# A change to a kernel

A Trainium2 kernel in raw Bass. Each change is traced through the code before it is run; then its result is given, and at the end why.

## The inputs

From the reference program:

~~~python
D_MODEL = 1024
BATCH = 1
SEQ = 512
DEPTH = 1
GRID_W = 64
CTX_LEN = 256
RET_HEADS = 4
RET_DK = 128
RET_DV = 128
RET_CHUNK = 128
WIN_HEADS = 8
WIN_KV_HEADS = 2
WIN_HEAD_DIM = 64
WINDOW = 128
WIN_BLOCK = 128
NA_HEADS = 8
NA_HEAD_DIM = 64
NA_ROWS_MAX = 8
NA_COLS = 16
N_EXPERTS = 16
EXPERT_HIDDEN = 1024
CAPACITY_FACTOR = 2
N_BRANCHES = 3
N_MOD = 6
ROPE_BASE = 10000.0
EPS = 1e-6
NEG_INF = -1e30
RET_QK = RET_HEADS * RET_DK
RET_V = RET_HEADS * RET_DV
WIN_Q = WIN_HEADS * WIN_HEAD_DIM
WIN_KV = WIN_KV_HEADS * WIN_HEAD_DIM
NA_W = NA_HEADS * NA_HEAD_DIM
IN_SPLITS = (('q_r', RET_QK), ('k_r', RET_QK), ('v_r', RET_V), ('g_r', RET_V),
             ('q_w', WIN_Q), ('k_w', WIN_KV), ('v_w', WIN_KV),
             ('q_n', NA_W), ('k_n', NA_W), ('v_n', NA_W),
             ('gates', N_BRANCHES * D_MODEL))
IN_COLS = 2 * RET_QK + 2 * RET_V + WIN_Q + 2 * WIN_KV + 3 * NA_W + N_BRANCHES * D_MODEL
KV_NAMES = ('k_r', 'v_r', 'k_w', 'v_w', 'k_n', 'v_n')
def setup_inputs(seed=0):
    out = dict(first_inputs(seed))
    for name, value in second_inputs(seed + 1).items():
        if name != "x":
            out[name + "_2"] = value
    return out
def setup_inputs(seed=0):
    import zlib
    import numpy as np
    out = dict(_drawn_inputs(seed))
    spreads = {}
    factors = {'b_mod': 2.985,
     'g_mix': 7.649,
     'g_ffn': 7.759,
     'ret_gn': 8.0,
     'win_sink': 8.0,
     'na_rpb': 8.0,
     'mla_q_norm_2': 8.0,
     'mla_kv_norm_2': 6.026,
     'gla_af_b_2': 5.416,
     'gla_ab_b_2': 5.725,
     'pool_scale_2': 4.481,
     'gla_af_w2_2': 3.973,
     'gla_ab_w2_2': 3.941,
     'gla_norm_2': 4.794}
    for name, (base, spread) in spreads.items():
        noise = np.random.default_rng([zlib.crc32(name.encode()), seed]).standard_normal(out[name].shape)
        drawn = base * np.exp(spread * noise) if base else spread * noise
        out[name] = jnp.asarray(drawn.astype(out[name].dtype))
    for name, factor in factors.items():
        out[name] = (out[name] * factor).astype(out[name].dtype)
    return out
~~~

## The kernel

This version passes the check below. Parts that the changes do not touch are left out, as marked.

~~~python
import concourse.bass as bass
from concourse import mybir
from contextlib import ExitStack
import numpy as np
P = 128
D = 1024
KT = D // P
CTX, SEQ = 256, 512
TOK = CTX + SEQ
TT = TOK // P
EPS = 1e-6
NE, CAP, FF = 16, 64, 1024
PAIRS = NE // 2
# ... lines 14 to 25 left out
LAYERS = (0, 1)
# ... lines 27 to 31 left out
def stream_plan():
    def cols(w, lead, name, c0, n):
        return [((name, t), w, lead, None, np.arange(c0 + t * P, c0 + t * P + P)) for t in range(n)]
# ... lines 35 to 40 left out
    def mod2(l, b):
# ... lines 42 to 55 left out
        for b, w, rows in ((0, "w_ret", None), (1, "w_win", win_rows), (2, "w_na", None)):
# ... lines 57 to 126 left out
ARENA = 53184 - 2 * KT * TOK - NSLOT * UNIT - 4096 - NPAR - NCONST - 520
def constants():
# ... lines 129 to 143 left out
    flip = np.zeros((P, P), f)
# ... lines 145 to 172 left out
    for g, w in enumerate((2, 4, 8, 16)):
        for n, off in ((CTX, 0), (SEQ, CTX)):
            tt = np.arange(n)
# ... lines 176 to 184 left out
def program(nc, dram, scratch, out):
# ... lines 186 to 188 left out
    AXX = mybir.AxisListType.X
    plan = [p[0] for p in stream_plan()]
    rounds = padded_tiles(len(plan)) // (NSLOT * 2)
    with ExitStack() as ctx:
        def sbuf(name, cols):
            return ctx.enter_context(nc.sbuf_tensor(name, [P, cols], f32))
        with nc.sbuf_tensor("residual", [P, KT * TOK], f32) as R, nc.sbuf_tensor("hidden", [P, KT * TOK], f32) as H:
            R3, H3 = (a[:, :].rearrange("p (k t) -> p k t", k=KT) for a in (R, H))
        Hhi, Hlo = (ctx.enter_context(nc.sbuf_tensor(n, [P, KT * TOK], f32r))[:, :].rearrange("p (k t) -> p k t", k=KT)
# ... lines 198 to 207 left out
        with nc.sbuf_tensor("arena", [P, ARENA], f32) as arena:
            pass
        arena_parts = ctx.enter_context(nc.sbuf_tensor("arena_parts", [P, ARENA], f32r))
        small = sbuf("small", 520)
        psum = ctx.enter_context(nc.psum_tensor("psum", [P, 8 * 512], f32))
        sems = {}
        def sem(name):
            if name not in sems:
                sems[name] = ctx.enter_context(nc.semaphore(name))
            return sems[name]
        psum_free = [sem(f"psum_free{i}") for i in range(3)]
        loaded = [sem(f"weights_loaded{i}") for i in range(NSLOT)]
        psum_full = sem("psum_full")
        group_no = {}
        def cols(*name):
            g = group_no[name]
            return psum[:, (g % 3) * 1024:(g % 3) * 1024 + 1024]
# ... lines 225 to 230 left out
        def area(at, n):
            assert at + n <= ARENA, (at, n, ARENA)
            return arena[:, at:at + n]
        def split(ap, **kw):
            (k, v), = kw.items()
            return ap.rearrange(f"p ({k} n) -> p {k} n", **kw)
# ... lines 237 to 250 left out
        cond2 = split(small[:, 136:152], a=KT)
# ... lines 252 to 262 left out
        m16 = small[:, 352:356]
        s16 = small[:, 356:360]
        r16 = small[:, 360:364]
        top8 = small[:, 364:372]
        aff = split(small[:, 372:436], a=4)
        posn = split(small[:, 436:500], a=4)
# ... lines 269 to 272 left out
        class Eng:
# ... lines 274 to 276 left out
            def at(self, value, key):
                return value if self.it is None else self.it * self.per.get(key, 0) + value
            def next(self, name, n=1):
                self.seen[name] = self.seen.get(name, 0) + n
                return sem(name), self.at(self.seen[name], name)
            def upto(self, name, total):
                self.seen[name] = max(total, self.seen.get(name, 0))
                return sem(name), self.at(total, name)
            def sig(self, name, n=1):
                self.made[name] = self.made.get(name, 0) + n
                self.last = (sem(name), self.made[name], name)
                return sem(name), n
            def read(self, *name):
                g = group_no[name]
                self.last = (psum_free[g % 3], g // 3 + 1, "slot")
                return psum_free[g % 3], 1
            def own(self):
                s, v, key = self.last
                return s, self.at(v, key)
            def written(self, *name):
                return psum_full, self.at(group_no[name] + 1, "groups")
            def taken(self, *name):
                g = group_no[name]
                return psum_free[g % 3], self.at(g // 3 + 1, "slot")
            def begin(self, it, per):
                self.it, self.per, self.start = it, per, (dict(self.seen), dict(self.made))
            def end(self, turns):
                seen, made = self.start
# ... lines 305 to 356 left out
        def branch_whole(key, b, t):
            return branch_low(key, b, t, arena)
        def branch_high(key, b, t):
            n = TOK if key == ("l", 0) else SEQ
# ... lines 361 to 363 left out
            return arena_parts[:, at:at + n]
# ... lines 365 to 371 left out
        modB = [split(Pm("bmod2" + str(l)), a=24) for l in LAYERS]
        modRow = {("mod1", b): area(D * b if b < 2 else RET + 19200, D) for b in range(6)}
        modRow.update({(("mod2", 0), 0): area(WIN + 10496, D), (("mod2", 0), 1): area(AT2, D),
                       (("mod2", 0), 2): area(RET + 19200, D)})
        modRow.update({(("mod2", 1), b): area(D * b, D) for b in range(3)})
        nSq = split(area(ARENA - 4 * TOK, 3 * TOK), a=3)
        nRs = area(ARENA - TOK, TOK)
        def attn_area(at):
            return (split(area(at, 2 * TOK), a=2), split(area(at + 2 * TOK, 2 * TOK), a=2),
# ... lines 381 to 390 stand in the diff
        eWR = split(area(XP + 20480, 128), a=KT)
        eA = area(XP + 20608, 512)
        eW = split(area(XP + 21120, 1024), a=2)
        eM = area(XP + 22144, 512)
        eC = area(XP + 22656, 512)
# ... lines 396 to 442 left out
        def _(pe):
            E = Eng(pe, "pe")
            state = dict(g=0, tile=0, owed=0, ended=0, token=0)
            def group(*name):
                g = state["g"]
                group_no[name] = g
                state["g"] += 1
                if g >= 3:
                    pe.wait_ge(psum_free[g % 3], E.at(g // 3, "slot"))
                return psum[:, (g % 3) * 1024:(g % 3) * 1024 + 1024]
            def mm(o, lhsT, rhs, start, stop):
                return nc.tensor.matmul(o, lhsT, rhs, start=start, stop=stop)
            def flip(o, a):
                return nc.tensor.transpose(o, a, C("ident")[0:a.shape[0], 0:a.shape[0]])
            def refill(ins):
                if state["owed"]:
                    ins.then_inc(sem("weights_used"), state["owed"])
# ... lines 460 to 485 left out
            def weight_parts(*name):
# ... lines 487 to 489 left out
                pe.wait_ge(sem("tile_split"), i + 1)
                return parts[:, i % 2, 0, :], parts[:, i % 2, 1, :]
            def project_tile(tile, name, chunks, first=False, src=(Hhi, Hlo), ready="hidden_ready"):
                hi, lo = weight_parts(*tile)
                ps = group(*name)
                for k in range(KT):
                    if first:
                        pe.wait_ge(*E.next(ready))
# ... lines 498 to 506 left out
            def project_tokens(tiles, name):
                ps = [group(*name, p) for p in range(TT // 2)]
                for i, tile in enumerate(tiles):
# ... lines 510 to 521 left out
                    if i < len(tiles) - 1:
                        ins.then_inc(sem("token_tile_used"), 1)
                        state["token"] += 1
                        split_reader.append((sem("token_tile_used"), state["token"]))
# ... lines 526 to 528 left out
            def modulation_sums(name, b, c):
                ps = group(name, "row", b)
                for k in range(KT):
                    w = weights((name, b), k)
                    for g in range(4):
                        ins = mm(ps[32 * g:32 * g + 2, 0:256], c[:, k, :], w[:, g * 256:(g + 1) * 256],
                                 k == 0, k == KT - 1)
                        if g == 0:
                            refill(ins)
                    done()
                ins.then_inc(psum_full, 1)
# ... lines 540 to 613 left out
            def branch_product(key, b, g, hi, lo):
                ps = group("branch", key, b, g)
                for t in range(4):
                    y_hi, y_lo = branch_high(key, b, t), branch_low(key, b, t)
                    half = (384,) * 2 if y_hi.shape[1] == TOK else (512,)
# ... lines 619 to 645 left out
            def w_out(key, tiles, chunks):
                for f in range(KT):
                    project_tile(tiles(f), ("out", key, f), chunks, first=f == 0, src=(mHi, mLo),
                                 ready="merged_parts")
# ... lines 650 to 750 left out
            modulation_sums(("mod2", 0), 1, cond2)
# ... lines 752 to 758 left out
            modulation_turn(("mod2", 0), 1)
            def na_score(ps, t, hh, qi):
# ... lines 761 to 763 left out
                return [(ps[:, 0:512], q, k[:, CTX:TOK], True, False),
                        (ps[:, 0:512], C("flip"), nB[:, 2 * t + hh, a0 * 64:(a0 + 8) * 64], False, True),
                        (ps[:, 512:768], q, k[:, 0:CTX], True, True)]
            attention("na", na_score,
                      lambda t, hh, kt: nV[:, kt, (2 * t + hh) * 64:(2 * t + hh) * 64 + 64], attn_area(AT2))
            for n in ("win", "na"):
                pe.wait_ge(*E.taken("O", n, 3))
            pe.wait_ge(*E.next("retention_ready", 4))
# ... lines 772 to 796 stand in the diff
            for tt in range(4):
# ... lines 798 to 819 stand in the diff
                for k in range(KT):
                    for e in range(2):
                        w = weights((kind, j, e), k)
                        before(e, k)
                        for half in range(2):
                            ins = mm(ps[e * 64:e * 64 + 64, half * 512:(half + 1) * 512],
                                     src[:, k, e * 64:(e + 1) * 64], w[:, half * 512:(half + 1) * 512],
                                     k == 0, k == KT - 1)
                            if half == 0:
                                refill(ins)
                        done()
                        if (e, k) == (1, KT - 1):
                            ins.then_inc(psum_full, 1)
                        after(e, k)
# ... lines 834 to 878 stand in the diff
                ins.then_inc(psum_full, 1)
            assert state["owed"] == 1 and state["tile"] % 2 == 0, state
            assert state["ended"] == state["tile"]
# ... lines 882 to 888 stand in the diff
            state["g"] += 6 * (turns - 1)
            state["tile"] += 48 * (turns - 1)
            state["ended"] = state["tile"]
            pair("last", PAIRS - 1, PAIRS - 1, None)
            pe.wait_ge(*E.taken("last", "exp_down"))
            for q in range(4):
# ... lines 895 to 902 stand in the diff
                own = ALL if l == 0 else IMG
                statistics(("pre", l), range(TT))
                for t in range(2):
                    project_tile((("gq", l), t), ("gq", l, t), own, first=t == 0)
                for t in range(2):
# ... lines 908 to 912 left out
                for d in range(2):
                    for t in range(2):
                        ps = group("decay", l, d, t)
                        for ci, (c0, n) in enumerate(ALL):
                            ins = mm(ps[:, ci * 512:ci * 512 + n], w2[32 * d:32 * d + 16, t * P:(t + 1) * P],
# ... lines 918 to 920 left out
                for t in range(2):
                    if l == 0:
                        modulation_sums(("mod2", 1), t, cond2)
                    project_tile((("mq", l), t), ("mq", l, t), own)
                if l == 0:
                    modulation_sums(("mod2", 1), 2, cond2)
# ... lines 927 to 1052 left out
        def _(act):
# ... lines 1054 to 1104 left out
            def shift_in(mod, col, chunks, parted=True):
                for k in range(KT):
# ... lines 1107 to 1115 left out
                    act_(Hhi[:, k, :], H3[:, k, :], ACT.Copy).then_inc(*E.sig("hidden_high"))
            def evac(name, dst, chunks=None, n=None, func=ACT.Copy, rows=(0, P), ahead=False, **kw):
                if ahead:
                    high()
                act.wait_ge(*E.written(*name))
                ps = cols(*name)[rows[0]:rows[1], :]
                src = ps[:, 0:n] if chunks is None else bank_view(ps, chunks)
                act_(dst, src, func, **kw).then_inc(*E.read(*name))
            def attention(name, pw, sink=False, before=None):
# ... lines 1125 to 1127 left out
                def exps(i):
                    t, hh, qi = us[i]
                    L, _ = spans(name, qi)
                    col = (t % 2) * 8 + qi * 2 + hh
                    act.wait_ge(*E.next("negmax_ready"))
                    if sink:
                        h = t + 4 * hh
                        act_(esink[:, col:col + 1], negmax[:, col:col + 1], ACT.Exp,
                             bias=Pm("sink")[:, h:h + 1])
# ... lines 1137 to 1142 left out
                    act_(pP[:, i % 2, 0:L + CTX], ps[:, 512 - L:768], ACT.Exp,
                                bias=negmax[:, col:col + 1], accum_out=sums[:, col:col + 1]).then_inc(*E.read("S", name, i))
                exps(0)
                for i in range(len(us)):
                    if i + 1 < len(us):
                        exps(i + 1)
                    if i % 2:
# ... lines 1150 to 1154 left out
                        act_(pT[:, i % 2, 0:n], ps[:, 0:n], ACT.Copy).then_inc(*E.read("T", name, i))
            def gates(key, chunks):
# ... lines 1157 to 1175 left out
                for k in range(KT):
                    act_(mHi[:, k, v], mMG[:, k, v], ACT.Copy).then_inc(*E.sig("merged_high"))
            act.wait_ge(*E.next("params_loaded", 16))
            act_(cond.rearrange("p a b -> p (a b)"), Pm("cond"), ACT.Silu).then_inc(*E.sig("cond_ready"))
            act_(cond2.rearrange("p a b -> p (a b)"), Pm("cond2"), ACT.Silu).then_inc(*E.sig("cond2_ready"))
            act_(lt1, Pm("decay"), ACT.Abs).then_inc(*E.sig("act_step"))
            act.wait_ge(*E.own())
            act_(lt2, lt1, ACT.Exp, scale=-1.0).then_inc(*E.sig("act_step"))
            act.wait_ge(*E.own())
            act_(lt1, lt2, ACT.Ln, bias=1.0).then_inc(*E.sig("decay_ln"))
# ... lines 1186 to 1200 left out
            for h in range(4):
                act.wait_ge(*E.next("exponent_ready"))
                e = rE if h % 2 == 0 else YC[:, 0:DW]
                act_(e, e, ACT.Exp).then_inc(*E.sig("decay_ready"))
# ... lines 1205 to 1215 left out
            act_(tick[:, 0:1], C("eps"), ACT.Copy).then_inc(*E.sig("act_stage_done"))
# ... lines 1217 to 1226 left out
            act_(tick[:, 0:1], C("eps"), ACT.Copy).then_inc(*E.sig("act_stage_done"))
            for t in range(4):
# ... lines 1229 to 1231 left out
                act_(nQ[0:64, t, :], ps[0:64, 0:SEQ], ACT.Copy, scale=0.125)
                act_(nQb[64:128, t, :], ps[64:128, 0:SEQ], ACT.Copy, scale=0.125).then_inc(*E.read("q_n", t))
            for t in range(4):
                evac(("k_n", t), tok_view(nK[:, t, :], ALL), ALL, ahead=True)
            token_evac(("v_n",), nV)
            modulation_rows(("mod2", 0), 1)
# ... lines 1238 to 1242 left out
            act_(tick[:, 0:1], C("eps"), ACT.Copy).then_inc(*E.sig("act_stage_done"))
# ... lines 1244 to 1250 left out
                act.wait_ge(*E.next("residual_ready"))
                square(R3, k, img)
            root("ffn", pick_tokens(2, 4))
            shift_in(modA, 24, IMG, parted=False)
            act.wait_ge(*E.own())
# ... lines 1256 to 1283 stand in the diff
                own = ALL if l == 0 else IMG
                view = (lambda a: a) if l == 0 else img
                if l == 0:
                    act.wait_ge(*E.next("ctx2_loaded", 16))
                    squares(R3, before=lambda k: act.wait_ge(*E.next("residual_ready")))
# ... lines 1289 to 1294 left out
                shift_in(modB[l], 0, ALL)
                for t in range(2):
                    evac(("gq", l, t), tok_view(gQ[:, t, :], own), own, scale=0.125, ahead=True)
                for t in range(2):
                    evac(("gk", l, t), tok_view(gK[:, t, :], ALL), ALL, ahead=True)
                token_evac(("gv", l), gV)
                evac(("small", l), tok_view(gSM, ALL), ALL, ahead=True)
                for d in range(2):
                    for t in range(2):
                        act.wait_ge(*E.written("decay", l, d, t))
                        ps = cols("decay", l, d, t)
                        bias = Pm(("afb", "abb")[d] + str(l))[:, t:t + 1]
                        act_(tok_view(gT1[:, 2 * d + t, :], ALL), bank_view(ps, ALL), ACT.Abs, bias=bias)\
# ... lines 1308 to 1310 left out
                act_(flat, flat, ACT.Exp, scale=-1.0).then_inc(*E.sig("act_step"))
                act.wait_ge(*E.own())
                act_(flat, flat, ACT.Ln, bias=1.0).then_inc(*E.sig("gla_ln"))
# ... lines 1314 to 1317 left out
                last = gB.rearrange("p a (c n) -> p (a c) n", n=P)[:, :, P - 1:P]
# ... lines 1319 to 1326 left out
                act_(flat, flat, ACT.Exp, scale=1.0 / 16).then_inc(*E.sig("key_decays"))
# ... lines 1328 to 1340 left out
                for c in OWN_CHUNKS[l]:
# ... lines 1342 to 1347 left out
                    act_(y, src, ACT.Copy).then_inc(*E.read("Y", l, c))
# ... lines 1349 to 1358 left out
                act_(tick[:, 0:1], C("eps"), ACT.Copy).then_inc(*E.sig("act_stage_done"))
                act.wait_ge(*E.next("dve_stage_done"))
                act.wait_ge(*E.next("pool_stage_done"))
                act_(mKR[64:96, :], gSM[64:96, :], ACT.Copy).then_inc(*E.sig("rope_key_ready"))
# ... lines 1363 to 1380 left out
                act_(tick[:, 0:1], C("eps"), ACT.Copy).then_inc(*E.sig("act_stage_done"))
# ... lines 1382 to 1390 left out
                for g in range(4):
# ... lines 1392 to 1397 left out
                    if l == 0:
                        act_(pX[:, x0 + 8:x0 + 8 + CTX], ps[:, 0:CTX], ACT.Copy)
                        act_(pX[:, x0 + 280:x0 + 408], ps[:, CTX:384], ACT.Copy)
                        act_(pX[:, x0 + 408:x0 + 792], ps[:, 512:896], ACT.Copy).then_inc(*E.read("px", l, g))
                    else:
                        act_(pX[:, x0 + 280:x0 + 792], ps[:, 0:SEQ], ACT.Copy).then_inc(*E.read("px", l, g))
# ... lines 1404 to 1412 left out
        def _(dve):
            E = Eng(dve, "dve")
            V = nc.vector
            stt, tt_, ts_ = V.scalar_tensor_tensor, V.tensor_tensor, V.tensor_scalar
            def add_square(k, view=lambda a: a):
                dve.wait_ge(*E.next("squares_ready", 1 if k > 1 else 2))
                dve.wait_ge(*E.own())
                tt_(view(nRs), view(nRs), view(nSq[:, (k - 1) % 3, :]), ALU.add).then_inc(*E.sig("squares_added"))
# ... lines 1421 to 1472 left out
            def attention(name, pw, y, col0, sink=False):
# ... lines 1474 to 1476 left out
                def maxes(i):
                    t, hh, qi = us[i]
                    L, _ = spans(name, qi)
# ... lines 1480 to 1530 left out
            def merge(key, chunks):
# ... lines 1532 to 1536 left out
                for f in range(0, KT, 2):
                    for b in range(3):
                        for g in (f, f + 1):
# ... lines 1540 to 1548 left out
                            if b:
                                ins = tt_(o, o, to, ALU.add)
                                if b == 1:
                                    ins.then_inc(*E.sig("dve_step"))
# ... lines 1553 to 1556 left out
                for k in range(KT):
                    dve.wait_ge(*E.next("merged_high"))
                    tt_(mLo[:, k, v], mMG[:, k, v], mHi[:, k, v], ALU.subtract).then_inc(*E.sig("merged_parts"))
            def modulation_add(name, b, mod, bias):
                dve.wait_ge(*E.written(name, "column", b))
                ps = cols(name, "column", b)
                tt_(mod[:, 8 * b:8 * b + 8, :], split(ps[:, 0:16], a=8), split(Pm(bias)[:, 16 * b:16 * b + 16], a=8),
                    ALU.add).then_inc(*E.read(name, "column", b))
                dve.wait_ge(*E.taken(name, "column", b))
            def gained(gm, mod, gain):
                stt(gm, mod[:, 8:16, :], 1.0, split(Pm(gain), a=KT), ALU.add, ALU.mult).then_inc(*E.sig("dve_step"))
# ... lines 1568 to 1572 left out
            ts_(lt2, Pm("decay"), 0.0, None, ALU.min).then_inc(*E.sig("dve_step"))
            dve.wait_ge(*E.own())
            tt_(lg, lt2, lt1, ALU.subtract).then_inc(*E.sig("dve_step"))
            dve.wait_ge(*E.own())
            ts_(lg[:, 4:8], lg[:, 4:8], -1.0, None, ALU.mult).then_inc(*E.sig("dve_step"))
# ... lines 1578 to 1590 left out
            def exponents(h):
# ... lines 1592 to 1595 left out
                ts_(e, rDist, 0.0, lg[:, h:h + 1], ALU.max, ALU.mult).then_inc(*E.sig("dve_step"))
                dve.wait_ge(*E.own())
                tt_(e, e, x2, ALU.add).then_inc(*E.sig("exponent_ready"))
            exponents(0)
            for h in range(4):
# ... lines 1601 to 1608 left out
                ins.then_inc(*E.sig("dve_step"))
                dve.wait_ge(*E.own())
                for pr in range(3):
# ... lines 1612 to 1621 left out
                    ins.then_inc(*E.read("rS", h, pr))
                if h:
                    modulation_add("mod1", 1 + h, modA, "bmod")
            for h in range(4):
                dve.wait_ge(*E.written("rmean", h))
                ps = cols("rmean", h)
                stt(A3[:, h, :], ps[:, 0:512], -1.0 / P, A3[:, h, :], ALU.mult, ALU.add).then_inc(*E.read("rmean", h))
            modulation_add("mod1", 5, modA, "bmod")
            stt(gmF.rearrange("p (a b) -> p a b", b=1), modA[:, 32:40, 0:1], 1.0,
                       Pm("gffn").rearrange("p (a b) -> p a b", b=1), ALU.add, ALU.mult).then_inc(*E.sig("dve_step"))
# ... lines 1632 to 1635 left out
            ts_(by_head(var), by_head(ps[:, 0:4 * TT]), 1.0 / P, EPS, ALU.mult, ALU.add)\
                .then_inc(*E.read("stat", "ret"))
            dve.wait_ge(*E.next("std_ready"))
            V.reciprocal(by_head(rstd), by_head(rstd)).then_inc(*E.sig("rstd_ready"))
            for h in range(4):
                dve.wait_ge(*E.written("rstd", ("ret", h)))
                ps = cols("rstd", ("ret", h))
                stt(A3[:, h, :], A3[:, h, :], Pm("retgn")[:, h:h + 1], ps[:, 0:SEQ], ALU.mult, ALU.mult)\
                    .then_inc(*E.read("rstd", ("ret", h)))
                dve.wait_ge(*E.taken("rstd", ("ret", h)))
                dve.wait_ge(*E.taken("g_r", h))
                tt_(A3[:, h, :], A3[:, h, :], rSG[:, h, :], ALU.mult).then_inc(*E.sig("retention_ready"))
# ... lines 1648 to 1655 left out
            dve.wait_ge(sem("rotated"), E.made["rotated"])
            V.tensor_copy(wKb[64:128, :], wK[64:128, :]).then_inc(*E.sig("dve_step"))
# ... lines 1658 to 1665 left out
            modulation_add(("mod2", 0), 1, modB[0], "bmod20")
# ... lines 1667 to 1674 left out
            for f in range(KT):
                dve.wait_ge(*E.written("out", 0, f))
                ps = cols("out", 0, f)
                stt(R3[:, f, CTX:TOK], ps[:, 0:SEQ], modA[:, 16 + f, 0:1], R3[:, f, CTX:TOK],
                           ALU.mult, ALU.add).then_inc(*E.read("out", 0, f))
# ... lines 1680 to 1682 left out
                    add_square(f - 1, img)
            add_square(KT - 1, img)
            inverse_std("ffn", 2, 4, D)
            scale_in("ffn", lambda k, c: gmF[:, k:k + 1])
            dve.wait_ge(*E.own())
# ... lines 1688 to 1709 stand in the diff
                V.max(top8[0:NE, :], a).then_inc(*E.sig("dve_step"))
                dve.wait_ge(*E.own())
                V.match_replace(b, top8[0:NE, :], a, -1.0).then_inc(*E.sig("dve_step"))
                dve.wait_ge(*E.own())
            ts_(eM[0:NE, :], eW[0:NE, (CAP // 8) % 2, :], 0.0, None, ALU.is_lt).then_inc(*E.sig("dve_step"))
            dve.wait_ge(*E.own())
            V.memset(eA[0:NE, :], 1.0).then_inc(*E.sig("dve_step"))
            dve.wait_ge(*E.own())
            V.tensor_tensor_scan(eC[0:NE, :], eA[0:NE, :], eM[0:NE, :], 0.0, ALU.mult, ALU.add).then_inc(*E.sig("dve_step"))
            dve.wait_ge(*E.own())
# ... lines 1720 to 1737 stand in the diff
                                     ps[:, 0:1024]).then_inc(*E.read("PG", q))
            def tokens(*name):
# ... lines 1740 to 1748 stand in the diff
                dve.wait_ge(*E.own())
                V.tensor_copy(tick[:, 6:7], ps[:, 0:1]).then_inc(*E.read(*n))
            def pair(tag, following):
                for f in range(KT):
                    dve.wait_ge(*E.next("combine_product"))
                    stt(R3[:, f, CTX:TOK], psum[:, (6 + f % 2) * 512:(7 + f % 2) * 512], modA[:, 40 + f, 0:1],
                        R3[:, f, CTX:TOK], ALU.mult, ALU.add).then_inc(*E.sig("combined"))
                dve.wait_ge(*E.taken(tag, "exp_gate"))
                dve.wait_ge(*E.written(tag, "exp_up"))
                ps = cols(tag, "exp_up")
# ... lines 1759 to 1772 stand in the diff
            dve.wait_ge(*E.upto("combined", E.made["combined"]))
            for q in range(4):
                dve.wait_ge(*E.written("comb", q))
                ps = cols("comb", q)
                for i in range(2):
                    f = 2 * q + i
                    ins = stt(R3[:, f, CTX:TOK], ps[:, i * 512:(i + 1) * 512], modA[:, 40 + f, 0:1],
# ... lines 1780 to 1782 left out
                    else:
                        ins.then_inc(*E.read("comb", q))
# ... lines 1785 to 1791 left out
            inverse_std("final", 2, 4, D)
            dve.wait_ge(*E.written("rstd", "final"))
            ps = cols("rstd", "final")
            for k in range(KT):
                stt(R3[:, k, CTX:TOK], R3[:, k, CTX:TOK], Pm("gfinal")[:, k:k + 1], ps[:, CTX:TOK],
                    ALU.mult, ALU.mult).then_inc(*E.sig("residual_ready"))
            spread_done("final")
            for l in LAYERS:
                own = ALL if l == 0 else IMG
                view = (lambda a: a) if l == 0 else (lambda a: a[:, CTX:TOK])
                L = str(l)
                gained(gmB, modB[l], "pre" + L)
                tt_(pgB, modB[l][:, 16:24, :], split(Pm("post" + L), a=KT), ALU.mult).then_inc(*E.sig("dve_step"))
# ... lines 1805 to 1813 left out
                for d in range(2):
                    for t in range(2):
# ... lines 1816 to 1818 left out
                        bias = Pm(("afb", "abb")[d] + L)[:, t:t + 1]
                        ts_(tok_view(gLM[:, 2 * d + t, :], ALL), bank_view(ps, ALL), bias, 0.0,
                                   ALU.add, ALU.min).then_inc(*E.read("decay", l, d, t))
# ... lines 1822 to 1824 left out
                tt_(flat(gLM), flat(gLM), flat(gT1), ALU.subtract).then_inc(*E.sig("dve_step"))
# ... lines 1826 to 1837 left out
                tt_(gTc[:, 12:24, :], end(12, 24, P - 1), gBc[:, 12:24, :], ALU.subtract).then_inc(*E.sig("dve_step"))
                dve.wait_ge(*E.own())
                tt_(flat(gB[:, 2:4, :]), flat(gT1[:, 2:4, :]), flat(gLM[:, 2:4, :]), ALU.add).then_inc(*E.sig("dve_step"))
# ... lines 1841 to 1846 left out
                for d in range(2):
                    a = flat(gT1[:, 2 * d:2 * d + 2, :])
                    tt_(a, a, flat(gK), ALU.mult).then_inc(*E.sig("decayed_keys"))
# ... lines 1850 to 1852 left out
                for d, order in enumerate(SCAN):
                    for n, c in enumerate(order[:-1]):
# ... lines 1855 to 1864 left out
                        ins.then_inc(*E.read("U", l, d, c))
                        dve.wait_ge(*E.taken("U", l, d, c))
                def chunk_exponents(c):
# ... lines 1868 to 1878 left out
                    ins.then_inc(*E.sig("dve_step"))
# ... lines 1880 to 1883 left out
                def chunk_products(c):
# ... lines 1885 to 1887 left out
                    for d in range(2):
                        x = QI[:, 2 * d:2 * d + 2, :]
                        tt_(x, x, gQ[:, :, c * P:(c + 1) * P], ALU.mult)
                        for b in range(2):
                            rows = slice(64 * b, 64 * b + 64)
# ... lines 1893 to 1899 left out
                for i in range(2):
                    V.memset(gChunk(i)[3].rearrange("p a s b n -> p (a s b n)"), 0.0).then_inc(*E.sig("dve_step"))
# ... lines 1902 to 1946 left out
                V.tensor_copy(v, ps[:, q0:q0 + qn]).then_inc(*E.sig("dve_step"))
# ... lines 1948 to 2072 left out
            pool.dma_start(eWR, dram["router"]).then_inc(sem("router_loaded"), 16)
# ... lines 2074 to 2160 left out
    for i, (name, w, lead, rows, cols) in enumerate(plan):
# ... lines 2162 to 2222 left out
~~~

## The check

Each version is built for the chip and then run in the instruction-level simulator with its race detector on. The run must end, and the outputs must be finite and agree with the reference within bounds. A version can fail by a data race, a semaphore race, a deadlock, NaN or inf, wrong values, a read of memory that it has not written, or a refusal by the build. The simulator fills memory that was never written with NaN and refuses most reads of bytes that still belong to an earlier tile.

## Change 1, to the kernel above

~~~diff
--- before.py
+++ after.py
@@ -381,10 +381,14 @@
                     split(area(at + 4 * TOK, 1024), a=2))
         XP = 0
         eP = H3[:, :, :].rearrange("p k t -> p (k t)")[:, 0:4096].rearrange("p (t n) -> p t n", t=4)
-        eHT = split(area(XP, 4096), a=4)
-        ePG = split(area(XP + 4096, 4096), a=PAIRS)
-        eYE = area(XP + 8192, D)
-        ePg = split(area(XP + 16384, 4096), a=4)
+        eHot = Hlo[:, :, :].rearrange("p k t -> p (k t)")[:, 0:4096].rearrange("p (t n) -> p t n", t=4)
+        eHi, eLo = (split(arena_parts[:, at:at + 4096], a=4) for at in (XP, XP + 10240))
+        ePG = split(arena_parts[:, XP + 4096:XP + 8192], a=PAIRS)
+        eYhi, eYlo = arena_parts[:, XP + 8192:XP + 9216], arena_parts[:, XP + 9216:XP + 10240]
+        eXT = area(XP + 14336, 1024)
+        eGate, eGateNext = area(XP + 15360, 1), area(XP + 15361, 1)
+        eSel = split(arena_parts[:, XP + 15872:XP + 16384], a=4)
+        eSelf = split(area(XP + 15872, 512), a=4)
         eXE = split(area(XP + 16384, 1024), a=KT)
         eSG, eHID = area(XP + 17408, 1024), area(XP + 18432, 1024)
         eHF = split(area(XP + 19456, 1024), a=KT)
@@ -772,25 +776,30 @@
             merge(0, IMG, [split(Y, a=4) for Y in (YA, YB, YC)], (), src0=CTX)
             w_out(0, lambda f: ("w_out", f), IMG)
             statistics("ffn", range(2, TT))
-            pe.wait_ge(*E.next("ffn_hidden_ready", KT))
-            for tt in range(4):
+            pe.wait_ge(*E.next("router_loaded", 16))
+            ps = [group("router", n) for n in range(2)]
+            for k in range(KT):
+                pe.wait_ge(*E.next("ffn_hidden_ready"))
+                for tt in range(4):
+                    at = (tt % 2) * 512
+                    ins = mm(ps[tt // 2][:, at:at + NE], H3[:, k, CTX + tt * P:CTX + (tt + 1) * P], eWR[:, k, :],
+                             k == 0, k == KT - 1)
+                    if k == KT - 1 and tt % 2:
+                        ins.then_inc(psum_full, 1)
+            def hidden_turn(tt):
                 ps = group("HT", tt)
                 for k in range(KT):
                     ins = flip(ps[:, k * P:(k + 1) * P], H3[:, k, CTX + tt * P:CTX + (tt + 1) * P])
                 ins.then_inc(psum_full, 1)
-            pe.wait_ge(*E.next("router_loaded", 16))
-            ps = group("router")
-            for tt in range(4):
-                for k in range(KT):
-                    ins = mm(ps[:, tt * NE:(tt + 1) * NE], H3[:, k, CTX + tt * P:CTX + (tt + 1) * P], eWR[:, k, :],
-                             k == 0, k == KT - 1)
-            ins.then_inc(psum_full, 1)
-            modulation_sums(("mod2", 0), 2, cond2)
+            for tt in range(3):
+                hidden_turn(tt)
             pe.wait_ge(*E.next("router_softmax"))
             ps = group("affT")
             for tt in range(4):
                 ins = flip(ps[0:NE, tt * P:(tt + 1) * P], aff[:, tt, :])
             ins.then_inc(psum_full, 1)
+            hidden_turn(3)
+            modulation_sums(("mod2", 0), 2, cond2)
             modulation_turn(("mod2", 0), 2, free=False)
             pe.wait_ge(*E.next("slots_ready"))
             ps = group("pos")
@@ -798,22 +807,34 @@
                 ins = nc.tensor.transpose(ps[:, tt * NE:(tt + 1) * NE], eC[0:NE, tt * P:(tt + 1) * P],
                                           C("ident")[0:NE, 0:NE])
             ins.then_inc(psum_full, 1)
-            pe.wait_ge(*E.next("assigned", 4))
-            for q in range(4):
+            def slot_turn(q):
                 ps = group("PG", q)
                 for i in range(2):
                     for tt in range(4):
                         j = 2 * q + i
-                        ins = flip(ps[:, i * 512 + tt * P:i * 512 + (tt + 1) * P], ePg[:, tt, j * P:(j + 1) * P])
+                        ins = flip(ps[:, i * 512 + tt * P:i * 512 + (tt + 1) * P], eP[:, tt, j * P:(j + 1) * P])
                 ins.then_inc(psum_full, 1)
-            for q in range(4):
-                pe.wait_ge(*E.taken("PG", q))
-                pe.wait_ge(*E.taken("HT", q))
-            def gather(ps, j, k):
+            def gather(tag, chosen, ready=lambda tt: None):
+                ps = group(tag, "XE")
                 for tt in range(4):
-                    ins = mm(ps[:, k * P:(k + 1) * P], eHT[:, tt, k * P:(k + 1) * P],
-                             eP[:, tt, bass.ds(j * P, P)], tt == 0, tt == 3)
-                return ins
+                    ready(tt)
+                    for half in range(2):
+                        for n, part in enumerate((eHi, eLo)):
+                            ins = mm(ps[:, half * 512:(half + 1) * 512], chosen[:, tt, 0:P],
+                                     part[:, tt, half * 512:(half + 1) * 512], tt == 0 and n == 0,
+                                     tt == 3 and n == 1)
+                ins.then_inc(psum_full, 1)
+            def slot_gates(chosen, j):
+                for tt in range(4):
+                    ins = mm(psum[:, 6 * 512:6 * 512 + 2], chosen[:, tt, 0:P], aff[:, tt, bass.ds(j * 2, 2)],
+                             tt == 0, tt == 3)
+                ins.then_inc(sem("pair_gates"), 1)
+            def gathered_turn(tag):
+                pe.wait_ge(*E.taken(tag, "XE"))
+                ps = group(tag, "XT")
+                for k in range(KT):
+                    ins = flip(ps[:, k * P:(k + 1) * P], eXT[:, k * P:(k + 1) * P])
+                ins.then_inc(psum_full, 1)
             def expert_product(tag, kind, j, src, before=lambda e, k: None,
                                after=lambda e, k: None):
                 ps = group(tag, kind)
@@ -834,45 +855,56 @@
             def pair(tag, named, j, following):
                 g = state["g"] - 1
                 def combine_step(e, k):
-                    if e:
-                        f = k
-                        if f == 0:
-                            pe.wait_ge(psum_free[g % 3], E.at(g // 3 + 1, "slot"))
-                        pe.wait_ge(*E.next("combined"))
-                        mm(psum[:, (6 + f % 2) * 512:(7 + f % 2) * 512], eYE[:, f * P:(f + 1) * P],
-                           arena[:, bass.ds(j * SEQ + (XP + 4096 - SEQ), SEQ)], True, True)\
-                            .then_inc(sem("combine_product"), 1)
+                    if e and k:
+                        for f in range(k - 1, k if k < KT - 1 else KT):
+                            if f == 0:
+                                pe.wait_ge(psum_free[g % 3], E.at(g // 3 + 1, "slot"))
+                            pe.wait_ge(*E.next("combined"))
+                            for n, y in enumerate((eYhi, eYlo)):
+                                ins = mm(psum[:, (6 + f % 2) * 512:(7 + f % 2) * 512], y[:, f * P:(f + 1) * P],
+                                         arena_parts[:, bass.ds(j * SEQ + (XP + 4096 - SEQ), SEQ)], n == 0, n == 1)
+                            ins.then_inc(sem("combine_product"), 1)
                 expert_product(tag, "exp_gate", named, eXE, after=combine_step)
-                def gather_step(e, k):
-                    if following is not None and e:
-                        f = k
-                        if f == 0:
-                            group(tag, "XE")
-                        ins = gather(cols(tag, "XE"), following, f)
-                        if f == KT - 1:
-                            ins.then_inc(psum_full, 1)
-                expert_product(tag, "exp_up", named, eXE, after=gather_step)
-                for half in range(2):
-                    if half == 0:
-                        pe.wait_ge(*E.next("expert_hidden"))
-                    else:
+                expert_product(tag, "exp_up", named, eXE)
+                if following is not None:
+                    pe.wait_ge(*E.next("selected"))
+                    gather(tag, eSel)
+                pe.wait_ge(*E.next("expert_hidden"))
+                ps = group(tag, "HF")
+                for f in range(KT):
+                    if f == 4:
                         pe.wait_ge(*E.taken(tag, "exp_up"))
-                    ps = group(tag, "HF", half)
-                    for i in range(4):
-                        f = 4 * half + i
-                        ins = flip(ps[:, i * P:(i + 1) * P], eHID[:, f * P:(f + 1) * P])
-                    ins.then_inc(psum_full, 1)
+                    ins = flip(ps[:, f * P:(f + 1) * P], eHID[:, f * P:(f + 1) * P])
+                    if f == 3:
+                        ins.then_inc(sem("hidden_turned"), 1)
+                ins.then_inc(psum_full, 1)
                 def transposed(e, k):
-                    if e == 0 and k % 4 == 0:
-                        pe.wait_ge(*E.taken(tag, "HF", k // 4))
-                expert_product(tag, "exp_down", named, eHF, transposed)
+                    if (e, k) == (0, 0):
+                        pe.wait_ge(*E.next("hidden_first"))
+                    if (e, k) == (0, 4):
+                        pe.wait_ge(*E.taken(tag, "HF"))
+                def between(e, k):
+                    if (e, k) == (1, 1) and following is not None:
+                        pe.wait_ge(sem("combined"), E.at(E.seen["combined"] + 1, "combined"))
+                        slot_gates(eSelf, following)
+                    if (e, k) == (1, 3) and following is not None:
+                        gathered_turn(tag)
+                expert_product(tag, "exp_down", named, eHF, transposed, between)
                 if following is not None:
-                    pe.wait_ge(*E.taken(tag, "XE"))
-            ps = group("XE", "first")
-            for k in range(KT):
-                ins = gather(ps, 0, k)
-            ins.then_inc(psum_full, 1)
-            pe.wait_ge(*E.taken("XE", "first"))
+                    pe.wait_ge(*E.taken(tag, "XT"))
+            def first_ready(tt):
+                pe.wait_ge(*E.next("assigned"))
+                pe.wait_ge(*E.taken("HT", tt))
+            gather("first", eHot, first_ready)
+            slot_gates(eP, 0)
+            slot_turn(0)
+            slot_turn(1)
+            gathered_turn("first")
+            slot_turn(2)
+            slot_turn(3)
+            for q in range(4):
+                pe.wait_ge(*E.taken("PG", q))
+            pe.wait_ge(*E.taken("first", "XT"))
             while state["g"] % 3:
                 ps = group("pad", state["g"])
                 ins = mm(ps[:, 0:2], C("ident"), C("ident")[:, 0:2], True, True)
@@ -882,7 +914,7 @@
             turns = PAIRS - 1
             with pe.Fori(0, turns) as it:
                 E.begin(it, {"groups": 6, "slot": 2, "ring": 16 * 24 // NSLOT, "expert_hidden": 1,
-                             "combined": 8})
+                             "combined": 8, "hidden_first": 1, "selected": 1})
                 pair("loop", 0, it, it + 1)
                 assert state["owed"] == 1
                 E.end(turns)
@@ -895,8 +927,9 @@
                 ps = group("comb", q)
                 for i in range(2):
                     f = 2 * q + i
-                    ins = mm(ps[:, i * 512:(i + 1) * 512], eYE[:, f * P:(f + 1) * P], ePG[:, PAIRS - 1, :],
-                             True, True)
+                    for n, y in enumerate((eYhi, eYlo)):
+                        ins = mm(ps[:, i * 512:(i + 1) * 512], y[:, f * P:(f + 1) * P], ePG[:, PAIRS - 1, :],
+                                 n == 0, n == 1)
                 ins.then_inc(psum_full, 1)
             statistics("final", range(2, TT))
             for l in LAYERS:
@@ -1256,28 +1289,48 @@
             act_(tick[:, 0:1], C("eps"), ACT.Copy).then_inc(*E.sig("act_stage_done"))
             act.wait_ge(*E.next("dve_stage_done"))
             act.wait_ge(*E.next("pool_stage_done"))
-            for tt in (0, 2):
-                evac(("HT", tt), eHT[:, tt, :], n=1024)
-            act.wait_ge(*E.next("router_max"))
-            act.wait_ge(*E.written("router"))
-            ps = cols("router")
+            act.wait_ge(*E.next("router_max", 2))
+            for n in range(2):
+                act.wait_ge(*E.written("router", n))
+                ps = cols("router", n)
+                for i in range(2):
+                    tt = 2 * n + i
+                    ins = act_(aff[:, tt, :], ps[:, i * 512:i * 512 + NE], ACT.Exp, bias=m16[:, tt:tt + 1],
+                               accum_out=s16[:, tt:tt + 1])
+                ins.then_inc(*E.read("router", n))
             for tt in range(4):
-                ins = act_(aff[:, tt, :], ps[:, tt * NE:(tt + 1) * NE], ACT.Exp, bias=m16[:, tt:tt + 1],
-                           accum_out=s16[:, tt:tt + 1])
-            ins.then_inc(*E.read("router"))
+                act.wait_ge(*E.written("HT", tt))
+                act_(eHi[:, tt, :], cols("HT", tt), ACT.Copy).then_inc(*E.sig("turned_high"))
             modulation_rows(("mod2", 0), 2)
             high_again()
+            evac(("first", "XE"), eXT, n=1024)
+            def take_gates():
+                act.wait_ge(*E.next("pair_gates"))
+                for e in range(2):
+                    rows = slice(64 * e, 64 * e + 64)
+                    ins = act_(eGateNext[rows, :], psum[rows, 6 * 512 + e:6 * 512 + e + 1], ACT.Copy)
+                ins.then_inc(*E.sig("gates_ready"))
+            take_gates()
             for q in (0, 2):
                 evac(("PG", q), ePG[:, 2 * q:2 * q + 2, :].rearrange("p a n -> p (a n)"), n=1024)
-            def pair(tag):
+            def pair(tag, following):
+                if following is not None:
+                    act_(eSel, eHot[:, :, bass.ds(following * P, P)], ACT.Copy).then_inc(*E.sig("selected"))
                 evac((tag, "exp_gate"), eSG, n=1024, func=ACT.Silu)
-                evac((tag, "HF", 0), eHF[:, 0:4, :].rearrange("p a n -> p (a n)"), n=512)
-                evac((tag, "exp_down"), eYE, n=1024)
+                act.wait_ge(*E.next("hidden_turned"))
+                act_(eHF[:, 0:4, :].rearrange("p a n -> p (a n)"), cols(tag, "HF")[:, 0:512], ACT.Copy)\
+                    .then_inc(*E.sig("hidden_first"))
+                if following is not None:
+                    evac((tag, "XE"), eXT, n=1024)
+                    take_gates()
+                act.wait_ge(*E.next("gate_set"))
+                act.wait_ge(*E.written(tag, "exp_down"))
+                act_(eYhi, cols(tag, "exp_down"), ACT.Copy, scale=eGate).then_inc(*E.sig("expert_high"))
             with act.Fori(0, PAIRS - 1) as it:
-                E.begin(it, {"groups": 6, "slot": 2})
-                pair("loop")
+                E.begin(it, {"groups": 6, "slot": 2, "hidden_turned": 1, "pair_gates": 1, "gate_set": 1})
+                pair("loop", it + 1)
                 E.end(PAIRS - 1)
-            pair("last")
+            pair("last", None)
             squares(R3, img, before=lambda k: act.wait_ge(*E.next("residual_ready")))
             root("final", pick_tokens(2, 4))
             for l in LAYERS:
@@ -1688,22 +1741,26 @@
             V.memset(tick[:, 1:2], 0.0).then_inc(*E.sig("dve_stage_done"))
             dve.wait_ge(*E.next("act_stage_done"))
             dve.wait_ge(*E.next("pool_stage_done"))
-            for tt in (1, 3):
-                dve.wait_ge(*E.written("HT", tt))
-                ps = cols("HT", tt)
-                V.tensor_copy(eHT[:, tt, :], ps[:, 0:1024]).then_inc(*E.read("HT", tt))
-            dve.wait_ge(*E.written("router"))
-            ps = cols("router")
-            V.reduce_max(m16, split(ps[:, 0:4 * NE], a=4), AXX, negate=True).then_inc(*E.sig("router_max"))
-            dve.wait_ge(*E.taken("router"))
+            def turned_low(tt):
+                dve.wait_ge(*E.next("turned_high"))
+                tt_(eLo[:, tt, :], cols("HT", tt), eHi[:, tt, :], ALU.subtract).then_inc(*E.read("HT", tt))
+            for n in range(2):
+                dve.wait_ge(*E.written("router", n))
+                ps = cols("router", n)
+                V.reduce_max(m16[:, 2 * n:2 * n + 2], split(ps, a=2)[:, :, 0:NE], AXX, negate=True)\
+                    .then_inc(*E.sig("router_max"))
+            dve.wait_ge(*E.taken("router", 0))
+            dve.wait_ge(*E.taken("router", 1))
             V.reciprocal(r16, s16).then_inc(*E.sig("dve_step"))
             dve.wait_ge(*E.own())
             tt_(aff, aff, r16.unsqueeze(2).to_broadcast([P, 4, NE]), ALU.mult)\
                 .then_inc(*E.sig("router_softmax"))
+            for tt in range(3):
+                turned_low(tt)
             dve.wait_ge(*E.written("affT"))
             ps = cols("affT")
             V.tensor_copy(eW[0:NE, 0, :], ps[0:NE, 0:512]).then_inc(*E.read("affT"))
-            modulation_add(("mod2", 0), 2, modB[0], "bmod20")
+            turned_low(3)
             dve.wait_ge(*E.taken("affT"))
             for n in range(CAP // 8):
                 a, b = eW[0:NE, n % 2, :], eW[0:NE, (n + 1) % 2, :]
@@ -1720,18 +1777,16 @@
             tt_(eC[0:NE, :], eC[0:NE, :], eM[0:NE, :], ALU.mult).then_inc(*E.sig("dve_step"))
             dve.wait_ge(*E.own())
             V.tensor_scalar_add(eC[0:NE, :], eC[0:NE, :], -1.0).then_inc(*E.sig("slots_ready"))
+            modulation_add(("mod2", 0), 2, modB[0], "bmod20")
             dve.wait_ge(*E.written("pos"))
             ps = cols("pos")
             V.tensor_copy(posn, split(ps[:, 0:4 * NE], a=4)).then_inc(*E.read("pos"))
             dve.wait_ge(*E.taken("pos"))
             slots = C("slots").unsqueeze(1).to_broadcast([P, NE, CAP])
             for tt in range(4):
-                p3 = split(eP[:, tt, :], a=NE)
-                tt_(p3, slots, posn[:, tt, :].unsqueeze(2).to_broadcast([P, NE, CAP]), ALU.is_equal).then_inc(*E.sig("dve_step"))
-                dve.wait_ge(*E.own())
-                tt_(split(ePg[:, tt, :], a=NE), p3, aff[:, tt, :].unsqueeze(2).to_broadcast([P, NE, CAP]),
-                    ALU.mult).then_inc(*E.sig("assigned"))
-            for q in (1, 3):
+                tt_(split(eHot[:, tt, :], a=NE), slots, posn[:, tt, :].unsqueeze(2).to_broadcast([P, NE, CAP]),
+                    ALU.is_equal).then_inc(*E.sig("assigned"))
+            def slots_turned(q):
                 dve.wait_ge(*E.written("PG", q))
                 ps = cols("PG", q)
                 V.tensor_copy(ePG[:, 2 * q:2 * q + 2, :].rearrange("p a n -> p (a n)"),
@@ -1740,9 +1795,15 @@
                 dve.wait_ge(*E.written(*name))
                 ps = cols(*name)
                 V.tensor_copy(eXE.rearrange("p a n -> p (a n)"), ps).then_inc(*E.read(*name))
-            tokens("XE", "first")
-            for i in range(2):
-                V.memset(eYE[:, i * 512:(i + 1) * 512], 0.0).then_inc(*E.sig("combined"))
+            def set_gates():
+                dve.wait_ge(*E.next("gates_ready"))
+                V.tensor_copy(eGate, eGateNext).then_inc(*E.sig("gate_set"))
+            set_gates()
+            slots_turned(1)
+            tokens("first", "XT")
+            slots_turned(3)
+            for y in (eYhi, eYlo):
+                V.memset(y.bitcast(f32), 0.0).then_inc(*E.sig("combined"))
             for n in [k for k in group_no if k[0] == "pad"]:
                 dve.wait_ge(*E.written(*n))
                 ps = cols(*n)
@@ -1759,14 +1820,22 @@
                 tt_(eHID[:, 0:512], eSG[:, 0:512], ps[:, 0:512], ALU.mult).then_inc(*E.sig("expert_hidden"))
                 tt_(eHID[:, 512:1024], eSG[:, 512:1024], ps[:, 512:1024], ALU.mult)\
                     .then_inc(*E.read(tag, "exp_up"))
+                dve.wait_ge(*E.written(tag, "HF"))
+                dve.wait_ge(*E.next("hidden_first"))
+                ps = cols(tag, "HF")
+                V.tensor_copy(eHF[:, 4:8, :].rearrange("p a n -> p (a n)"), ps[:, 512:1024])\
+                    .then_inc(*E.read(tag, "HF"))
                 if following:
-                    tokens(tag, "XE")
-                dve.wait_ge(*E.written(tag, "HF", 1))
-                ps = cols(tag, "HF", 1)
-                V.tensor_copy(eHF[:, 4:8, :].rearrange("p a n -> p (a n)"), ps[:, 0:512])\
-                    .then_inc(*E.read(tag, "HF", 1))
+                    tokens(tag, "XT")
+                dve.wait_ge(*E.next("expert_high"))
+                stt(eYlo, cols(tag, "exp_down"), eGate, eYhi, ALU.mult, ALU.subtract)\
+                    .then_inc(*E.read(tag, "exp_down"))
+                if following:
+                    dve.wait_ge(*E.taken(tag, "exp_down"))
+                    set_gates()
             with dve.Fori(0, PAIRS - 1) as it:
-                E.begin(it, {"groups": 6, "slot": 2, "combine_product": 8})
+                E.begin(it, {"groups": 6, "slot": 2, "combine_product": 8, "hidden_first": 1, "gates_ready": 1,
+                             "expert_high": 1})
                 pair("loop", True)
                 E.end(PAIRS - 1)
             pair("last", False)
~~~

### Trace

1. The diff, in order.
   - Areas: eHot over Hlo; eHi, eLo, ePG, eYhi, eYlo, eSel in `arena_parts`; eXT, eGate, eGateNext, eSelf in `arena`.
   - PE, before the loop: two router groups, `hidden_turn`, `slot_turn`, `gather` into "XE", `slot_gates` into bank 6, `gathered_turn` into "XT".
   - PE, `pair`: the combine reads eYhi/eYlo one tile later; one HF group replaces two; new semaphores selected, hidden_turned, hidden_first, pair_gates.
   - ACT: router exps, eHi, gates, eSel, eXT, and eYhi with a gate scale.
   - DVE: eLo, eHot, the gate copy, "XT" into eXE, and eYlo after `expert_high`.

2. Areas. The largest ends are eLo at 14336, eXT at 15360, the gates at 15362, eSel from 15872 to 16384, where eXE starts. None of these overlap. eP is now never written under its own name. `residual` and `hidden` are opened and closed before Hhi and Hlo are allocated, and ARENA subtracts only `2 * KT * TOK` for all of them. Hlo over H would make eHot and eP the same bytes, as arena and arena_parts are. The allocating lines are partly left out, so this is not decided by a printed line, but the size formula supports it.

3. Router phase slots, counting from residue r: router0 r, router1 r+1, HT0 r+2, HT1 r, HT2 r+1, affT r+2, HT3 r. HT1 waits for ACT's read of router0, which needs `router_max` 2 from DVE, and both router groups are already issued. affT waits for HT0, which DVE frees with `turned_low(0)` after the softmax. HT3 waits for HT1, freed before affT is read. The mod2 row group waits for HT2, also freed by then. No cycle shows here.

4. hidden_turn(3) reads H while eHot later overwrites part of it. DVE writes eHot after `E.written("pos")`, and "pos" is issued after hidden_turn(3) on PE, where matmuls complete in program order, as the Trainium skill's TensorE page states. That orders it.

5. Group count of one loop trip, taking base 0 since pads run until `state["g"] % 3` is 0. exp_gate 0 (slot 0), exp_up 1 (slot 1), XE 2 (slot 2), HF 3 (slot 0), exp_down 4 (slot 1), XT 5 (slot 2). XT is last because `between` calls `gathered_turn` at (1, 3), after `expert_product` has already called `group(tag, "exp_down")`. Six groups and two per slot match `"groups": 6, "slot": 2`.

6. Combine count: k=1..6 give f=0..5, and k=7 gives `range(6, 8)`, so f=6 and 7. Eight `combined` waits and eight `combine_product` increments agree with the per-trip 8.

7. Does the combine still wait for the expert output? `g = state["g"] - 1` names the last group of the previous trip. Before, the order was exp_gate, exp_up, XE, HF0, HF1, exp_down, so slot 2 was exp_down, whose release followed the write of eYE. Now g is XT, also slot 2. `pe.wait_ge(psum_free[g % 3], E.at(g // 3 + 1, "slot"))` therefore waits for DVE's read of XT.

8. DVE's order in `pair`: HF half to eHF, `tokens(tag, "XT")` which releases XT, then `dve.wait_ge(*E.next("expert_high"))`, then `stt(eYlo, ...)` and the release of exp_down. XT is released before eYlo is written, and it depends on neither ACT's eYhi write nor the end of exp_down on PE.

9. Could `combined` order it? Start value is 2 from the two memsets; trip 0 adds 8, giving 10. In trip 1 f=0 needs 9 and f=1 needs 10, both already met in trip 0. Only f=2, needing 11, waits for DVE's trip 1, which comes after eYlo. So f=0 and f=1 have no such edge.

10. Other PE waits between the end of trip 0 and f=0 of trip 1: `E.taken(tag, "XT")` (same event); exp_gate's `group` waits slot 0, which is HF; weight arrivals follow PE's own use. The first wait on slot 1, hence on exp_down being read, is in `group(tag, "exp_up")`, after the whole exp_gate product with its combines. The hidden weight helper lines are not guessed at, but no ACT or DVE instruction printed inside their loops feeds weights.

11. So trip 1's `mm(... y[:, f * P:(f + 1) * P] ...)` for f=0, 1 is unordered with `act_(eYhi, cols(tag, "exp_down"), ...)` and with the eYlo write. These are SBUF bytes read by PE and written by ACT and DVE. Four exp_gate weight tiles lie before f=0, but elapsed time is no ordering.

12. Bank 6: `slot_gates` at (1, 1) waits for `combined` 9, the count after DVE's f=6 read in trip 0 (2+7), so its write is guarded. ACT's `take_gates` read comes after the XE evacuation. The next combine f=0 writes bank 6 after XT only. XT follows XE's release, which precedes `take_gates`. DVE's `set_gates`, which waits for `gates_ready`, comes after XT too. This is a second unordered pair, from the same misplaced wait.

13. First trip: f=0 reads both eYhi and eYlo after `combined` 1, which the eYhi memset alone supplies. A pad read by DVE comes after both memsets and would close it through slot 2; whether a pad exists depends on g modulo 3, and that count is not formed here.

14. Gates in the loop: eGate is rewritten after `E.taken(tag, "exp_down")`, which follows `expert_high`, so ACT has finished reading it. eGateNext is rewritten after `hidden_turned`, which follows DVE's `expert_hidden` of the next trip, after `set_gates`. Both hold.

15. eSel is rewritten by ACT at the next trip's start. ACT has by then passed `pair_gates`, issued after the last read of eSel/eSelf. That holds. `hidden_first` is awaited by two engines without being consumed, and its counts match.

16. Deadlock in the trip: exp_down at (0, 4) waits for HF, which DVE releases after `hidden_first`, an ACT step with no dependence on exp_down. XE is evacuated by ACT before `gate_set` is awaited, and the gate was set in the previous trip. No cycle found.

17. Weighing: the combine waits for XT in place of exp_down, so from trip 1 the reads of eYhi/eYlo have no ordering edge on any schedule. Values may come out right through timing, but the race detector should report it. No build refusal or hang was found ahead of it. A data race is the forecast.

Verdict before the run: it fails with a data race (chance of passing: 6 in 100).

### Result

The version read memory that it had not written, or went out of bounds.

~~~text
RuntimeError: Attempt to read data for sbuf tensor hidden (id: 7) accessed memory that's potentially conflicting with
  - hidden_low (line 197, 
~~~

## Trying a fix

The message, cut after "line 197,", refuses a read under the name `hidden` of bytes conflicting with `hidden_low`. Step 2 noted that `Hlo` likely shares bytes with H. DVE writes `eHot` through `Hlo`, but `slot_gates(eP, 0)` and `slot_turn` read the same bytes through `eP`, still built on `H3`. The new `eHot` line set this off. `eSelf` repeats the slip: ACT writes `eSel` through `arena_parts`, and PE reads `eSelf` through `arena`. Each float32 view must come from the tensor that is written, since a copy would need more space. Behind it stands steps 7 to 13's race: `state["g"] - 1` now names XT, while `state["g"] - 2` names exp_down. The first `combined` also covers only `eYhi`, so each memset signal is made to cover the same columns of both parts.

~~~diff
--- before.py
+++ after.py
@@ -381,5 +381,5 @@
                     split(area(at + 4 * TOK, 1024), a=2))
         XP = 0
-        eP = H3[:, :, :].rearrange("p k t -> p (k t)")[:, 0:4096].rearrange("p (t n) -> p t n", t=4)
+        eP = Hlo[:, :, :].rearrange("p k t -> p (k t)")[:, 0:4096].bitcast(f32).rearrange("p (t n) -> p t n", t=4)
         eHot = Hlo[:, :, :].rearrange("p k t -> p (k t)")[:, 0:4096].rearrange("p (t n) -> p t n", t=4)
         eHi, eLo = (split(arena_parts[:, at:at + 4096], a=4) for at in (XP, XP + 10240))
@@ -389,5 +389,5 @@
         eGate, eGateNext = area(XP + 15360, 1), area(XP + 15361, 1)
         eSel = split(arena_parts[:, XP + 15872:XP + 16384], a=4)
-        eSelf = split(area(XP + 15872, 512), a=4)
+        eSelf = split(arena_parts[:, XP + 15872:XP + 16384].bitcast(f32), a=4)
         eXE = split(area(XP + 16384, 1024), a=KT)
         eSG, eHID = area(XP + 17408, 1024), area(XP + 18432, 1024)
@@ -854,5 +854,5 @@
                         after(e, k)
             def pair(tag, named, j, following):
-                g = state["g"] - 1
+                g = state["g"] - 2
                 def combine_step(e, k):
                     if e and k:
@@ -1803,6 +1803,8 @@
             tokens("first", "XT")
             slots_turned(3)
-            for y in (eYhi, eYlo):
-                V.memset(y.bitcast(f32), 0.0).then_inc(*E.sig("combined"))
+            for i in range(2):
+                for y in (eYhi, eYlo):
+                    ins = V.memset(y[:, i * 512:(i + 1) * 512].bitcast(f32), 0.0)
+                ins.then_inc(*E.sig("combined"))
             for n in [k for k in group_no if k[0] == "pad"]:
                 dve.wait_ge(*E.written(*n))
~~~

Both float32 views now carry the name under which their bytes are written, without new space. The combine's first wait moves to slot 1, where exp_down's release follows `eYhi`, `eYlo` and `take_gates`. Before the loop it names an older slot 1 group that is also read, so the count can be met. `combined` still starts at 2. The risks are how `bitcast` is tracked by name and a further race that the early stop hid. A pass is somewhat more likely than not. Chance of passing: 66 in 100.

The patched version stopped with an error in the simulator.

~~~text
RuntimeError: Attempt to read from psum tensor psum but that data is in the middle of an accumulation group. 
~~~

### A second try, on top of the first

The naming refusal is gone, so the first fault was cured as far as this run went, and one it hid now shows. The message says `psum` was read inside an open accumulation group and names no instruction. In `pair`, `expert_product` numbers exp_down 4 and XT 5, but `between` calls `gathered_turn` at (1, 3). XT's `psum_full` increment therefore lands while e=1 still has k=4 to 7 to add. `E.written(tag, "exp_down")` counts to exp_down's number plus one, so XT's increment satisfies it, and ACT's `act_(eYhi, cols(tag, "exp_down"), ...)` reads open sums. Step 5 counted the groups but not the order of their signals. The increments must follow the group numbers. Turning XT directly after `expert_product` supplies that and leaves slots and counts alone. The printed groups before the loop signal in order.

~~~diff
--- before.py
+++ after.py
@@ -888,8 +888,7 @@
                         pe.wait_ge(sem("combined"), E.at(E.seen["combined"] + 1, "combined"))
                         slot_gates(eSelf, following)
-                    if (e, k) == (1, 3) and following is not None:
-                        gathered_turn(tag)
                 expert_product(tag, "exp_down", named, eHF, transposed, between)
                 if following is not None:
+                    gathered_turn(tag)
                     pe.wait_ge(*E.taken(tag, "XT"))
             def first_ready(tt):
~~~

The fifth `psum_full` increment of a trip now comes from exp_down's last matmul and the sixth from XT, so both waits count what they name. Six groups, two per slot and the combine's wait on slot 1 stay as they are. No cycle appears: XT needs only ACT's read of XE, which precedes ACT's wait for exp_down. A later race or a numerical miss may still be hidden, but a pass is the likelier outcome. Chance of passing: 77 in 100.

The patched version passed the check.

The runs bear out the `eP` view and the later `gathered_turn`: each refusal went away with the try that changed its line. The `eSelf` view was never refused by itself, because the first run stopped before the loop, and it rests on the same rule. The patched version was not run on a chip. The patch cures both reported faults. It gives up turning XT amid exp_down's products. The hunks for `state["g"] - 2` and the halved memsets are not proven: no run reported a race, and none tested them alone. They rest on the printed order of waits and signals.

## Why change 1 failed

The rule that decides the first refusal is the check's own: in most reads, bytes that belong to one tensor may not be read under the name of another, even where both names give the same address. The old kernel kept it, because its DVE wrote `eP` under the name PE read, with `p3 = split(eP[:, tt, :], a=NE)`, and it had no `eSelf`.

The second refusal rests on what a count can tell. `psum_full` counts signals, not groups, so `E.written` can be true before a group's own signal when a group of a later number signals ahead of it. Before the change exp_down was the last group of a trip. XE was opened inside exp_up's product, but its signal came in `after` at (1, KT - 1), behind exp_up's own, so the signals still followed the numbers.

On a chip the refusal itself likely harms nothing. If the equal-sized tensors share addresses, the bytes are the same 0s and 1s, and PE has waited on `assigned`.

The early signal is different: it lets ACT read sums that PE is still adding to. The Trainium skill's PSUM page treats a TensorE write and a ScalarE read in one bank and quadrant at once as a collision.

The trace in hindsight. Step 2 went wrong. It wrote "eP is now never written under its own name" and then took the overlap of Hlo and H as support, "as arena and arena_parts are". It assumed that equal bytes make two names interchangeable. The added line `V.memset(y.bitcast(f32), 0.0)` showed how a 4-byte view keeps its owner.

Step 5 placed XT last by number, saw that it is turned at (1, 3), and did not ask when each group signals. Step 8 has the same gap: DVE's wait for XT counts six signals of the trip, so it does depend on the end of exp_down on PE. ACT's wait for exp_down is the one that passes too soon.

Step 17 therefore found nothing ahead of the race, and forecast a loop fault where one is met before the loop.

On the printed lines steps 7, 9 and 11 hold, as does step 8's remark that XT is released before eYlo is written. The bank 6 pair of step 12 rests on the same wait. No run reported these races: both failing runs stopped on a refused read. The patched version orders them by exp_down's release.

To carry over. When a change moves a buffer's writes to an overlapping tensor of another dtype, check every remaining read for the tensor it names: most reads through a view of the old tensor fail this check although the bytes coincide, while a bitcast of the written one does not. When groups share one counting semaphore, check also that they signal in the order of their numbers.
